# A change to a kernel

A Trainium2 kernel in Tile. Each change is traced through the code before it is run; then its result is given, and at the end why.

## The inputs

From the reference program:

~~~python
D_MODEL = 1024
BATCH = 1
SEQ = 128
DEPTH = 2
DEC_BATCH = 1
DEC_SEQ = 1024
PAST_LEN = 128
GRID_W = 64
HEAD_DIM = 64
N_ATT_HEADS = 4
ATT_WIDTH = N_ATT_HEADS * 2 * HEAD_DIM
N_FOURIER_GROUPS = 4
FOURIER_GROUP_DIM = 64
FOURIER_WIDTH = N_FOURIER_GROUPS * FOURIER_GROUP_DIM
N_GMLP_HEADS = 4
GMLP_HEAD_DIM = 64
GMLP_WIDTH = N_GMLP_HEADS * GMLP_HEAD_DIM
CHUNK = 128
MIX_WIDTH = ATT_WIDTH + FOURIER_WIDTH + GMLP_WIDTH
IN_WIDTH = 4 * ATT_WIDTH + 2 * FOURIER_WIDTH + 3 * GMLP_WIDTH
ROPE_THETA = 10000.0
DEEPNORM_ALPHA = (2.0 * DEPTH) ** 0.25
DEEPNORM_BETA = (8.0 * DEPTH) ** -0.25
LN_EPS = 1e-5
RMS_EPS = 1e-5
BLOCK_Q = 128
kernel_name = 'hybrid_diffattn_fnet_gmlp_flow_step'
_drawn_inputs = setup_inputs
def setup_inputs(seed: int = 0) -> dict:
    key = jax.random.key(seed)
    ks = jax.random.split(key, 20)
    f32 = jnp.float32
    def nrm(k, shape, s):
        return jax.random.normal(k, shape, f32) * s
    return {
        'x_prompt': nrm(ks[0], (BATCH, SEQ, D_MODEL), 1.0),
        'x_sample': nrm(ks[1], (DEC_BATCH, DEC_SEQ, D_MODEL), 1.0),
        'c': nrm(ks[2], (DEC_BATCH, D_MODEL), 1.0),
        'cache_k': nrm(ks[3], (DEC_BATCH, DEPTH, N_ATT_HEADS, PAST_LEN, 2 * HEAD_DIM), 1.0),
        'cache_v': nrm(ks[4], (DEC_BATCH, DEPTH, N_ATT_HEADS, PAST_LEN, 2 * HEAD_DIM), 1.0),
        'c_ctx': nrm(ks[5], (D_MODEL,), 1.0),
        'w_ada': nrm(ks[6], (DEPTH, D_MODEL, 3 * D_MODEL), D_MODEL ** -0.5),
        'b_ada': nrm(ks[7], (DEPTH, 3 * D_MODEL), 0.02),
        'w_in': nrm(ks[8], (DEPTH, D_MODEL, IN_WIDTH), D_MODEL ** -0.5),
        'w_out': nrm(ks[9], (DEPTH, MIX_WIDTH, D_MODEL), DEEPNORM_BETA * MIX_WIDTH ** -0.5),
        'lam_q1': nrm(ks[10], (DEPTH, HEAD_DIM), 0.1),
        'lam_k1': nrm(ks[11], (DEPTH, HEAD_DIM), 0.1),
        'lam_q2': nrm(ks[12], (DEPTH, HEAD_DIM), 0.1),
        'lam_k2': nrm(ks[13], (DEPTH, HEAD_DIM), 0.1),
        'subln_w': 1.0 + nrm(ks[14], (DEPTH, 2 * HEAD_DIM), 0.02),
        'fourier_w': nrm(ks[15], (DEPTH, N_FOURIER_GROUPS, FOURIER_GROUP_DIM, FOURIER_GROUP_DIM), FOURIER_GROUP_DIM ** -0.5),
        'gmlp_ws': nrm(ks[16], (DEPTH, N_GMLP_HEADS, CHUNK, CHUNK), CHUNK ** -0.5),
        'gmlp_bs': nrm(ks[17], (DEPTH, N_GMLP_HEADS, CHUNK), 0.02),
        'ln_g': 1.0 + nrm(ks[18], (DEPTH, D_MODEL), 0.02),
        'ln_b': nrm(ks[19], (DEPTH, D_MODEL), 0.02),
    }
def setup_inputs(seed=0):
    import zlib
    import numpy as np
    out = dict(_drawn_inputs(seed))
    spreads = {}
    factors = {'cache_k': 6.319,
     'cache_v': 5.984,
     'lam_q1': 8.0,
     'lam_k1': 8.0,
     'lam_q2': 5.034,
     'lam_k2': 4.164,
     'subln_w': 8.0,
     'gmlp_bs': 8.0}
    for name, (base, spread) in spreads.items():
        noise = np.random.default_rng([zlib.crc32(name.encode()), seed]).standard_normal(out[name].shape)
        drawn = base * np.exp(spread * noise) if base else spread * noise
        out[name] = __import__('jax').numpy.asarray(drawn.astype(out[name].dtype))
    for name, factor in factors.items():
        out[name] = (out[name] * factor).astype(out[name].dtype)
    return out
~~~

## The kernel

This version passes the check below. Parts that the changes do not touch are left out, as marked.

~~~python
import math
from contextlib import ExitStack
import numpy as np
import concourse.bass as bass
import concourse.tile as tile
from concourse import mybir
from concourse._compat import with_exitstack
F32 = mybir.dt.float32
F32R = mybir.dt.float32r
AF = mybir.ActivationFunctionType
ALU = mybir.AluOpType
AX = mybir.AxisListType
D = 1024
L = 2
H = 4
SEQ_S = 1024
SEQ_P = 128
NT = 9
TOK = 1152
CH = 384
KT = 8
ALPHA = (2.0 * L) ** 0.25
LN_EPS = 1e-5
# ... lines 24 to 34 stand in the diff
    return ap.bitcast(F32)
@with_exitstack
def backbone_step(ctx, tc, xs, xp, cT, w_ada, b_ada, w_in, w_out, ckT, cv, lamv, sub, wf, wsT, bsT,
                  ln_g, ln_b, cst, rope, dft, y_s, y_p, new_k, new_v):
    nc = tc.nc
    pe, dve, act, pool, sp = nc.tensor, nc.vector, nc.scalar, nc.gpsimd, nc.sync
    cp = ctx.enter_context(tc.tile_pool(name="cp", bufs=1))
    hp = ctx.enter_context(tc.tile_pool(name="hp", bufs=1))
    wp = ctx.enter_context(tc.tile_pool(name="wp", bufs=3))
    bp = ctx.enter_context(tc.tile_pool(name="bp", bufs=1))
    st = ctx.enter_context(tc.tile_pool(name="st", bufs=4))
    ps = ctx.enter_context(tc.tile_pool(name="ps", bufs=1, space=bass.MemoryType.PSUM))
    dr = ctx.enter_context(tc.tile_pool(name="dr", bufs=1, space=bass.MemoryType.DRAM))
    def psS(shape=(128, 3, 512), name="S"):
        return ps.tile(list(shape), F32, name=name, tag="S", bufs=2)
    def psM(shape=(128, 512), name="mm"):
        return ps.tile(list(shape), F32, name=name, tag="mm", bufs=2)
    def tW(shape, name="w", dt=F32R):
        return wp.tile(list(shape), dt, name=name, tag="W", bufs=3)
    def tX(shape, name="x", dt=F32):
        tag = X_TAGS.get(name, "X")
        return wp.tile(list(shape), dt, name=name, tag=tag, bufs=X_BUFS[tag])
    def tB(tag, shape, name, dt=F32R):
        return bp.tile(list(shape), dt, name=name, tag=tag, bufs=2)
    def tR(shape=(128, TOK), name="r", dt=F32):
        return bp.tile(list(shape), dt, name=name, tag="R", bufs=3)
    def tP(shape=(128, TOK), name="p", dt=F32):
        return bp.tile(list(shape), dt, name=name, tag="P", bufs=3)
    def tA(shape=(128, 2, NT, 256), name="a", dt=F32R):
        return bp.tile(list(shape), dt, name=name, tag="A", bufs=1)
    def small(shape, name, bufs=3, dt=F32):
        return st.tile(list(shape), dt, name=name, tag=name, bufs=bufs)
    cs = cp.tile([128, 256], F32, name="cs")
    sp.dma_start(cs, cst[:, 0:256])
    ident, onesm = cs[:, 0:128], cs[:, 128:256]
    rp = cp.tile([128, 2, SEQ_S], F32, name="rp")
    epsr = cp.tile([128, 1], F32, name="epsr")
    halfn = cp.tile([128, 1], F32, name="halfn")
    dve.memset(epsr, RMS_EPS)
    dve.memset(halfn, -0.5)
    sel2 = cp.tile([128, 2, 2], F32, name="sel2")
    dve.memset(sel2, 0.0)
# ... lines 77 to 82 stand in the diff
    mix_d = [dr.tile([128, NT, 6, 128], F32, name=f"mix_{l}") for l in range(L)]
# ... lines 84 to 101 stand in the diff
        act.activation(s, s, AF.Exp)
        sb = tX([128, L], "zz")
        sp.dma_start(sb, sub)
        for l in range(L):
            dve.scalar_tensor_tensor(neglam[:, l:l + 1], s[:, L + l:L + l + 1], -LAM_INIT[l], s[:, l:l + 1],
                                     op0=ALU.add, op1=ALU.subtract)
            dve.tensor_scalar(subs[:, l:l + 1], sb[:, l:l + 1], -0.5 * (1.0 - LAM_INIT[l]), None, op0=ALU.mult)
    def mods_bias(l, part):
        ba = tX([2, D], "ba")
        sp.dma_start(ba, b_ada[l, part * D:(part + 1) * D].partition_broadcast(2))
        return ba
    def mods_finish(l, part, acc, ba):
        for n in range(2):
            dve.tensor_tensor(ba[:, n * 512:(n + 1) * 512], acc[n], ba[:, n * 512:(n + 1) * 512], op=ALU.add)
        if part == 2:
            sp.dma_start(gate_d[l], ba)
            return
        pt = psM((128, KT, 2), "modt")
        for kt in range(KT):
            pe.transpose(pt[:, kt, :], ba[:, kt * 128:(kt + 1) * 128], ident[0:2, 0:2])
        if part == 1:
# ... lines 123 to 171 stand in the diff
        for i in range(2):
            dve.bn_stats(bs[:, i], src[:, i * 512:(i + 1) * 512])
        mv = small([128, 2], "mv")
        dve.bn_aggr(mv, bs)
        rs = small([128, 2], "rs")
        dve.tensor_scalar(rs[:, 0:1], mv[:, 1:2], LN_EPS, None, op0=ALU.add)
        pool.tensor_tensor(rs[:, 1:2], rs[:, 0:1], halfn, op=ALU.pow)
        return mv[:, 0:1], rs[:, 1:2]
    def normalize(dst, src, on_act=False):
        mu, rstd = norm_stats(src)
        if on_act:
            nb = small([128, 1], "nb")
            dve.scalar_tensor_tensor(nb, mu, -1.0, rstd, op0=ALU.mult, op1=ALU.mult)
            act.activation(dst, src, AF.Identity, bias=nb, scale=rstd)
# ... lines 186 to 194 stand in the diff
        for c in range(3):
            Hc[c] = hp.tile([128, 2, KT, CH], F32R, name=f"H{c}", tag=f"H{c}", bufs=1)
    def make_h(l, t, xn):
        cnd = 1 if t == 8 else 0
        c, o = t // 3, (t % 3) * 128
        for half in range(2):
            ks = slice(half * 4, half * 4 + 4)
            h32 = tX([128, 4, 128], "h32")
            pt = psS((128, 4, 128), "xt")
            for j in range(4):
                kt = half * 4 + j
                pe.transpose(pt[:, j, :], xn[:, kt * 128:(kt + 1) * 128], ident)
            for j in range(4):
                kt = half * 4 + j
                sc, sh = modT[l][:, 1, kt, cnd:cnd + 1], modT[l][:, 0, kt, cnd:cnd + 1]
                if half == 0 or l:
                    act.activation(h32[:, j], pt[:, j], AF.Identity, bias=sh, scale=sc)
                else:
                    dve.tensor_scalar(h32[:, j], pt[:, j], sc, sh, op0=ALU.mult, op1=ALU.add)
# ... lines 214 to 240 stand in the diff
        z = psM((128, len(ts), 256), "zt")
        for i, t in enumerate(ts):
# ... lines 243 to 253 stand in the diff
        act.activation(tmp, tmp, AF.Ln, bias=1.0)
        act.activation(tmp, tmp, AF.Exp, scale=-1.0)
        dve.tensor_tensor(dst, z, tmp, op=ALU.mult)
    def rotate(z, c, scale, dst, prompt):
        n = CH if c < 2 else 256
        zz = tX([128, CH], "zz")
        sh = tX([128, CH], "sh")
        act.activation(zz, z, AF.Copy, scale=scale)
        if c == 2:
            act.activation(prompt, zz[:, 256:384], AF.Copy)
        sl = slice(c * CH, c * CH + n)
# ... lines 265 to 275 left out
    class KUnit:
        def __init__(self, l, h):
            self.u = (l, U_K + h)
            self.l, self.h = l, h
        def begin(self):
            K = self.K = tB("K", [128, 2, TOK], "K")
            kp = self.kp = small([128, 128], "kp", 2)
            kc = tX([128, 128], "kc")
            sp.dma_start(kc, ckT[self.l, self.h])
            split_k(K, slice(SEQ_S, TOK), kc)
            res["k", self.l, self.h] = K, kp
        def chunk(self, c, z):
            r = rotate(z, c, 1.0, None, self.kp)
            split_k(self.K, slice(c * CH, c * CH + r.shape[1]), r)
            if c == 2:
                sp.dma_start(new_k[self.l, self.h], self.kp)
    class QUnit:
        def __init__(self, l, h):
            self.u = (l, U_Q + h)
            self.key = ("q", l, h)
        def begin(self):
            self.r, self.p = tR(name="qr"), small([128, 128], "qp", 2)
            res[self.key] = self.r, self.p
        def chunk(self, c, z):
            rotate(z, c, 0.125, self.r, self.p)
    class VUnit:
        def __init__(self, l, h):
            self.u = (l, U_V + h)
            self.l, self.h = l, h
        def begin(self):
            V = self.V = tB("V", [128, 2, NT, 128], "V")
            self.vp = small([128, 128], "vp", 2)
            vc = tX([128, 128], "vc")
            sp.dma_start(vc, cv[self.l, self.h])
            act.activation(V[:, 0, 8], vc, AF.Copy)
# ... lines 311 to 319 stand in the diff
            n = 3 if c < 2 else 2
            sl = slice(3 * c, 3 * c + n)
            act.activation(V[:, 0, sl], pt[:, :n], AF.Copy)
            if c == 2:
                act.activation(self.vp, pt[:, 2], AF.Copy)
                sp.dma_start(new_v[self.l, self.h], self.vp)
            dve.tensor_tensor(V[:, 1, sl], pt[:, :n], f(V[:, 0, sl]), op=ALU.subtract)
    class GUnit:
        def __init__(self, l, u, key):
            self.u = (l, u)
            self.key = key
        def begin(self):
            self.gs = res[self.key] = tR(name="gs")
        def chunk(self, c, z):
            silu_to(self.gs[:, c * CH:(c + 1) * CH], z, tX([128, CH], "gt"))
    finished = set()
# ... lines 336 to 373 stand in the diff
            self.debt = 0.0
    def softmax_diff(l, p1, p2, zz, name):
# ... lines 376 to 385 stand in the diff
        act.activation(m, ms, AF.Identity, bias=epsr)
        act.activation(sq[:, :n], m, AF.Ln)
        act.activation(sq[:, :n], sq[:, :n], AF.Exp, scale=-0.5)
        pool.tensor_tensor(m, m, sq[:, :n], op=ALU.mult)
        pool.tensor_tensor(m, m, sq[:, :n], op=ALU.mult)
        pool.tensor_tensor(gs[:, sl], gs[:, sl], sq[:, :n], op=ALU.mult)
        dve.scalar_tensor_tensor(gs[:, sl], m, 3.0, gs[:, sl], op0=ALU.subtract, op1=ALU.mult)
    class Head:
# ... lines 394 to 398 left out
        def pack(self, p):
            qr, qs = self.qr, slice(p * 256, p * 256 + 256)
            Q = self.Q = tX([128, 3, 256], "Q", F32R)
# ... lines 402 to 404 left out
            act.activation(Q[0:64, 1], qr[64:128, qs], AF.Copy)
            pool.tensor_tensor(Q[0:64, 2], qr[0:64, qs], f(Q[0:64, 0]), op=ALU.subtract)
            pool.tensor_tensor(Q[64:128, 2], qr[64:128, qs], f(Q[64:128, 1]), op=ALU.subtract)
            return Q
        def score(self, Q, i, m, zz):
            S, K = psS(), self.K
            ql = slice((i % 2) * 128, (i % 2) * 128 + 128)
            r = slice(64 * m, 64 * m + 64)
# ... lines 413 to 418 stand in the diff
            dve.tensor_reduce(nm, S[:, :, :CH], axis=AX.XY, op=ALU.max, negate=True)
            P = tP(name="P")
            act.activation(P.rearrange("p (c k) -> p c k", c=3), S[:, :, :CH], AF.Exp, bias=nm,
                           accum_out=zz[:, m:m + 1])
            return P
        def transpose(self, i, a):
            if i % 2 == 0:
                self.A = tA()
            T = psS((128, 3, 4, 128), "T")
            ql = slice((i % 2) * 128, (i % 2) * 128 + 128)
            for kt in range(NT):
                pe.transpose(T[:, kt // 3, kt % 3, :], a[:, kt * 128:(kt + 1) * 128], ident)
            hi = self.A[:, 0, :, ql].rearrange("p (c k) q -> p c k q", c=3)
            lo = self.A[:, 1, :, ql].rearrange("p (c k) q -> p c k q", c=3)
            act.activation(hi, T[:, :, 0:3], AF.Copy)
            dve.tensor_tensor(lo, T[:, :, 0:3], f(hi), op=ALU.subtract)
        def values(self, p):
            pv = psS((128, 2, 256), "pv")
            for kt in range(NT):
# ... lines 438 to 520 stand in the diff
                turn = hd, i, p1
    TG = [[0, 1], [2, 3], [4, 5], [6, 7], [8]]
    def local_u(l):
        ug = res["u", l] = tB("V", [128, NT, 256], "ug", F32)
        w = load_w256(l, U_U)
        for ts in TG:
            z = yield from mm_tok(w, ts)
            act.activation(ug[:, ts[0]:ts[-1] + 1], z, AF.Copy)
        w = load_w256(l, U_GM)
        for ts in TG:
            z = yield from mm_tok(w, ts)
            t = tX([128, 2, 256], "gmt")[:, :len(ts)]
            g = tX([128, 2, 256], "gmg")[:, :len(ts)]
            silu_to(g, z, t)
            sl = ug[:, ts[0]:ts[-1] + 1]
            pool.tensor_tensor(sl, sl, g, op=ALU.mult)
    def local_vm(l):
        vm = res["vm", l] = tB("K", [128, NT, 256], "vm", F32)
        w = load_w256(l, U_VM)
        for ts in TG:
# ... lines 541 to 553 left out
            for i in range(n):
                sl = v[:, i // H, (i % H) * 64:(i % H) * 64 + 64]
                dve.tensor_scalar(sl, sl, mv[:, i, 0:1], rs[:, i:i + 1], op0=ALU.subtract, op1=ALU.mult)
    def local_f(l):
        ff = [tX((128, 4, 256), "ff") for _ in range(2)]
        fp = small([128, 1, 256], "fp", 1)
        res["f", l] = ff, fp
        w = load_w256(l, U_F)
        for ts in TG:
            z = yield from mm_tok(w, ts)
            t = ts[0] % 4
            act.activation(fp if ts[0] == 8 else ff[ts[0] // 4][:, t:t + 2], z, AF.Copy)
# ... lines 566 to 595 left out
    def split(hi, lo, src, eng=None):
        act.activation(hi, src, AF.Copy)
        (eng or pool).tensor_tensor(lo, src, f(hi), op=ALU.subtract)
# ... lines 599 to 601 left out
        bd = tX([128, 2, 128], "bd")
        pool.memset(bd, 0.0)
        pw = psS((128, 2, 64), "pw")
        bds = tX([128, 2, 128], "bds")
# ... lines 606 to 611 left out
        bdr = tX([128, 2, 2, 128], "bdr", F32R)
# ... lines 613 to 621 left out
    def local_fourier(l):
# ... lines 623 to 627 left out
        bdr, fo = [], []
# ... lines 629 to 640 left out
        dftp = tX((128, 256), "dftp")
        sp.dma_start(dftp, cst[:, 512:768])
        for j in range(2):
# ... lines 644 to 683 left out
            vs = tX((128, 2, 256), "vs")
# ... lines 685 to 691 left out
    def load_w_out(l):
        wo = {}
        def load(kt, hi, lo):
            raw = tX((128, D), "woraw")
# ... lines 696 to 698 left out
        for kt, tg in ((0, "V"), (1, "K")):
# ... lines 700 to 704 left out
        for i, kt in enumerate((2, 3, 6)):
# ... lines 706 to 708 left out
        t = tB("V", [128, 2, D], "wob")
        load(7, t[:, 0], t[:, 1])
        ta = tA((128, 4, D), "woa")
        for i, kt in enumerate((4, 5)):
            load(kt, ta[:, 2 * i], ta[:, 2 * i + 1])
        return wo
    MIX = (0, 1, 2, 3, 6, 7, 4, 5)
    def out_proj(l, wo):
# ... lines 717 to 729 stand in the diff
            sp.dma_start(x, x1_d[t] if l else (xp if t == 8 else xs[t * 128:(t + 1) * 128]))
            mx = tW((128, 2, KT, 128), "mx")
            split(mx[:, 0, 0:6], mx[:, 1, 0:6], mr, dve if t == 8 else pool)
            for j in range(2):
                split(mx[:, 0, 6 + j], mx[:, 1, 6 + j], F[j][:, t * 128:(t + 1) * 128])
            r = tX((128, D), "rr")
            for n in range(2):
                z = psM((128, 512), "y")
                ns = slice(n * 512, (n + 1) * 512)
                i = 0
                for k, kt in enumerate(MIX):
                    for a, b in PASSES:
                        pe.matmul(z, lhsT=mx[:, a, k, :], rhs=wo[kt][b][:, ns], start=i == 0, stop=i == 23)
# ... lines 743 to 750 stand in the diff
            if l + 1 < L:
                sp.dma_start(x1_d[t], r)
                normalize(x, r, on_act=True)
# ... lines 754 to 779 stand in the diff
        post = Stream(local_gmlp(l))
        fill.gens.append(Units([GUnit(l, U_GF + j, ("gf", l, j)) for j in range(2)]).gen(range(2)))
        fill.fill(1000)
        four = None
        while fill.gens:
            post.fill(700)
            fill.fill(1500)
        post.drain()
        four = Stream(local_fourier(l))
        four.drain()
# ... lines 790 to 795 left out
def _constants():
# ... lines 797 to 810 left out
    rope = np.zeros((128, 2, SEQ_S), np.float32)
# ... lines 812 to 815 left out
        rope[p, 0] = np.cos(ang)
        rope[p, 1] = np.sin(ang) * (1 if half else -1)
# ... lines 818 to 825 left out
    dft = dft.astype(np.float32)
    d = dft.reshape(2, 2, 2, 128, 512).transpose(0, 1, 3, 2, 4).reshape(2, 2, 128, 1024)
    return cst, rope, d
def kernel(**inputs):
    import concourse.bacc as bacc
    from concourse.bass_utils import run_bass_kernel_spmd
    a = {k: np.asarray(v) for k, v in inputs.items()}
    cst, rope, dft = _constants()
# ... lines 834 to 840 stand in the diff
        "w_out": a["w_out"],
        "ckT": a["cache_k"][0].transpose(0, 1, 3, 2),
        "cv": a["cache_v"][0],
        "lamv": np.concatenate([a[n].reshape(-1) for n in ("lam_q1", "lam_q2", "lam_k1", "lam_k2")]).reshape(1, 512),
        "sub": a["subln_w"].T,
        "wf": a["fourier_w"].reshape(L, 2, 128, 64),
        "wsT": a["gmlp_ws"].transpose(0, 3, 1, 2),
        "bsT": a["gmlp_bs"].transpose(0, 2, 1),
        "ln_g": a["ln_g"],
        "ln_b": a["ln_b"],
        "cst": cst,
        "rope": rope,
        "dft": dft,
    }
    outs = {"y_s": (SEQ_S, D), "y_p": (SEQ_P, D), "new_k": (L, H, 128, SEQ_P), "new_v": (L, H, SEQ_P, 128)}
    arrays = {f"in_{k}_dram": np.ascontiguousarray(v) for k, v in arrays.items()}
# ... lines 857 to 865 left out
~~~

## The check

Each version is built for the chip and then run in the instruction-level simulator with its race detector on. The run must end, and the outputs must be finite and agree with the reference within bounds. A version can fail by a data race, a semaphore race, a deadlock, NaN or inf, wrong values, a read of memory that it has not written, or a refusal by the build. The simulator fills memory that was never written with NaN and refuses most reads of bytes that still belong to an earlier tile. Tile gives a tile its slot at its first write; tiles of one tag take their slots in the order in which the code first writes them, while other ready work may be reordered; a deadlock over slots is found when the kernel is built.

## Change 1, to the kernel above

~~~diff
--- before.py
+++ after.py
@@ -24,11 +24,23 @@
 RMS_EPS = 1e-5
 LAM_INIT = [0.8 - 0.6 * math.exp(-0.3 * l) for l in range(L)]
 SWAP = [k ^ 16 for k in range(32)]
+PACE = 2
+SHARE = [1, 1, 1, 1]
 EARLY, LATE = 200, 0
-FILL = [1700, 1700, 1700, 3800]
+MODS_POOL = (1, 5)
+MSTART = 0
+MFILL = 300
+HELD = (4000, 6000, 3800)
+START_X = (1, 1, 1, 0, 1, 1, 1, 3)
+START_W = (0, 0, 1, 2, 0, 0, 0, 0)
+H_POOL = ()
+AFF = 3
+NACT = ()
+NEARLY = 6
+FILL = [1500, 1500, 1700, 3000]
 U_Q, U_K, U_V, U_G, U_F, U_GF, U_U, U_VM, U_GM = 0, 4, 8, 12, 16, 18, 20, 22, 24
-X_TAGS = {"wr": ("wraw", "woraw", "wada", "tabr", "mr"), "z": ("zz", "sh", "gt", "vT", "h32", "gmt", "gmg", "fot", "vs", "bd", "pqp", "ws", "kc", "vc"), "Q": ("Q", "bdr", "wsr"),
-          "sq": ("sq", "wft", "dftp", "msq", "bds")}
+X_TAGS = {"wr": ("wraw", "woraw", "wada", "tabr", "mr", "ba"), "z": ("zz", "sh", "gt", "vT", "gmt", "gmg", "fot", "vs", "bd", "pqp", "ws", "kc", "vc", "Pp", "modacc"), "Q": ("Q", "bdr", "wsr", "h32"),
+          "sq": ("sq", "wft", "dftp", "msq", "bds", "cb", "cs4")}
 X_BUFS = {"wr": 2, "z": 3, "Q": 2, "sq": 3, "X": 2}
 X_TAGS = {n: t for t, names in X_TAGS.items() for n in names}
 def f(ap):
@@ -77,6 +89,7 @@
     for c in range(2):
         dve.memset(sel2[:, c, c:c + 1], 1.0)
     csil = cp.tile([128, KT, 2], F32, name="csil")
+    cb = tX([128, 2, 16], "cb")
     modT = [cp.tile([128, 2, KT, 2], F32, name=f"modT{l}") for l in range(L)]
     gate_d = dr.tile([L, 2, D], F32, name="gate_d")
     x1_d = [dr.tile([128, D], F32, name=f"x1_{t}") for t in range(NT)]
@@ -84,18 +97,19 @@
     neglam = cp.tile([128, L], F32, name="neglam")
     subs = cp.tile([128, L], F32, name="subs")
     def silu_c():
-        c_in = tX([128, KT * 2], "zz")
-        sp.dma_start(c_in, cT)
+        sp.dma_start(cb, cT)
+        c_in = cb[:, 0]
         e = tX([128, KT * 2], "gt")
         t = act.activation(e, c_in, AF.Tanh, scale=0.5)
         with tc.issue_after(t.ins):
             act.preload_act_table_set("natural_log_exp_and_others")
         dve.tensor_scalar(e, e, 0.5, 0.5, op0=ALU.mult, op1=ALU.add)
-        dve.tensor_tensor(csil.rearrange("p k c -> p (k c)"), c_in, e, op=ALU.mult)
+        c2 = csil.rearrange("p k c -> p (k c)")
+        dve.tensor_tensor(c2, c_in, e, op=ALU.mult)
     def small_consts():
-        lt = tX([128, 512], "lamt")
+        lt = tB("K", [128, 512], "lamt", F32)
         sp.dma_start(lt, lamv.partition_broadcast(128))
-        pr = tX([128, 256], "lamp")
+        pr = tB("V", [128, 256], "lamp", F32)
         dve.tensor_tensor(pr, lt[:, 0:256], lt[:, 256:512], op=ALU.mult)
         s = tX([128, 4], "gt")
         dve.tensor_reduce(s, pr.rearrange("p (a d) -> p a d", a=4), axis=AX.X, op=ALU.add)
@@ -123,49 +137,27 @@
             dve.tensor_scalar(modT[l][:, 1], pt, 1.0, None, op0=ALU.add)
         else:
             dve.tensor_copy(modT[l][:, 0], pt)
-    def mods_first():
-        ba = {part: mods_bias(0, part) for part in (1, 0)}
-        acc = {1: [psM((2, 512), "macc") for _ in range(2)]}
-        am = psS((2, 2, 512), "macc")
-        acc[0] = [am[:, 0], am[:, 1]]
-        x0 = []
-        for part, tags in ((1, "AVV"), (0, "KKWW")):
-            src, kt = {}, 0
-            for tg in tags:
-                n = 4 if tg == "A" else 2
-                t = (tA((128, n, D), "wa", F32) if tg == "A" else tW((128, n, D), "wa", F32) if tg == "W"
-                     else tB(tg, (128, n, D), "wa", F32))
-                for i in range(0, n, 2):
-                    k2 = kt + i
-                    sp.dma_start(t[:, i:i + 2], w_ada[0, k2 * 128:(k2 + 2) * 128, part * D:(part + 1) * D]
-                                 .rearrange("(k p) n -> p k n", p=128))
-                    src[k2], src[k2 + 1] = t[:, i], t[:, i + 1]
-                kt += n
-            for kt in range(KT):
-                for n in range(2):
-                    pe.matmul(acc[part][n], lhsT=csil[:, kt, :], rhs=src[kt][:, n * 512:(n + 1) * 512],
-                              start=kt == 0, stop=kt == KT - 1)
-            mods_finish(0, part, acc[part], ba[part])
-            if part == 1:
-                x0 = [load_x0(t) for t in range(3)]
-        return x0
     def mods(l, part):
         acc = [tX([128, D], "macc") for _ in range(2)]
         for kt in range(KT):
             w = tX([128, D], "wada")
             sp.dma_start(w, w_ada[l, kt * 128:(kt + 1) * 128, part * D:(part + 1) * D])
             for c in range(2):
-                with tc.high_priority(offset=-LATE):
-                    if kt == 0:
-                        dve.tensor_scalar(acc[c], w, csil[:, kt, c:c + 1], None, op0=ALU.mult)
-                    else:
-                        dve.scalar_tensor_tensor(acc[c], w, csil[:, kt, c:c + 1], acc[c], op0=ALU.mult, op1=ALU.add)
+                k = csil[:, kt, c:c + 1]
+                if kt == 0:
+                    dve.tensor_scalar(acc[c], w, k, None, op0=ALU.mult)
+                elif c == 1 and kt in MODS_POOL:
+                    act.activation(w, w, AF.Copy, scale=k)
+                    pool.tensor_tensor(acc[c], acc[c], w, op=ALU.add)
+                else:
+                    dve.scalar_tensor_tensor(acc[c], w, k, acc[c], op0=ALU.mult, op1=ALU.add)
             yield 1000
-        mres = psM((2, 512), "mres"), psM((2, 512), "mres")
+        ba = mods_bias(l, part)
+        mres = psS((2, 2, 512), "mres")
         for n in range(2):
             for c in range(2):
-                pe.matmul(mres[n], lhsT=sel2[:, c], rhs=acc[c][:, n * 512:(n + 1) * 512], start=c == 0, stop=c == 1)
-        mods_finish(l, part, mres, mods_bias(l, part))
+                pe.matmul(mres[:, n], lhsT=sel2[:, c], rhs=acc[c][:, n * 512:(n + 1) * 512], start=c == 0, stop=c == 1)
+        mods_finish(l, part, [mres[:, n] for n in range(2)], ba)
         yield 1000
     def norm_stats(src):
         bs = small([128, 2, 6], "bns")
@@ -186,9 +178,11 @@
         else:
             dve.tensor_scalar(dst, src, mu, rstd, op0=ALU.subtract, op1=ALU.mult)
     def load_x0(t):
-        xn = (tR if t % 2 else tP)((128, D), "x0")
+        if t in (5, 6, 8):
+            xn = tX((128, D), "x0") if t == 5 else tB("K" if t == 6 else "V", (128, D), "x0", F32)
+        else:
+            xn = (tR if t % 2 else tP)((128, D), "x0")
         sp.dma_start(xn, xp if t == 8 else xs[t * 128:(t + 1) * 128])
-        normalize(xn, xn)
         return xn
     Hc = {}
     def new_h():
@@ -214,27 +208,114 @@
             hi, lo = Hc[c][:, 0, ks, o:o + 128], Hc[c][:, 1, ks, o:o + 128]
             act.activation(hi, h32, AF.Copy)
             pool.tensor_tensor(lo, h32, f(hi), op=ALU.subtract)
-    def load_unit(l, u, hi, lo):
-        raw = tX([128, KT, 128], "wraw")
+    def make_h_pair(l, c, kp, xs3):
+        h32 = tX([128, 2, CH], "h32")
+        if c == 1 and kp % 2 == 0:
+            pts = [psM((128, CH), "xt") for _ in range(2)]
+        else:
+            pt = psS((128, 2, 512), "xt")
+            pts = [pt[:, 0, :CH], pt[:, 1, :CH]]
+        for j in range(2):
+            kt = 2 * kp + j
+            pt = pts[j]
+            for i, xn in enumerate(xs3):
+                pe.transpose(pt[:, i * 128:(i + 1) * 128], xn[:, kt * 128:(kt + 1) * 128], ident)
+            for cnd, sl in ((0, slice(0, 256 if c == 2 else CH)), (1, slice(256, CH))):
+                if cnd == 0 or c == 2:
+                    sc, sh = modT[l][:, 1, kt, cnd:cnd + 1], modT[l][:, 0, kt, cnd:cnd + 1]
+                    if j and c >= AFF:
+                        dve.tensor_scalar(h32[:, j, sl], pt[:, sl], sc, sh, op0=ALU.mult, op1=ALU.add)
+                    else:
+                        act.activation(h32[:, j, sl], pt[:, sl], AF.Identity, bias=sh, scale=sc)
+        ks = slice(2 * kp, 2 * kp + 2)
+        hi, lo = Hc[c][:, 0, ks], Hc[c][:, 1, ks]
+        act.activation(hi, h32, AF.Copy)
+        (pool if c * 4 + kp in H_POOL else dve).tensor_tensor(lo, h32, f(hi), op=ALU.subtract)
+    def start(proj):
+        raw = [hp.tile([128, 3, KT, 256], F32, name="wa", tag=f"H{c}", bufs=1) for c in (1, 2)]
+        raw.append(tA((128, 2, KT, 256), "wa", F32))
+        raw = [r[:, i] for r in raw for i in range(r.shape[1])]
+        xn = []
+        Hc[0] = hp.tile([128, 2, KT, CH], F32R, name="H0", tag="H0", bufs=1)
+        z = psS(name="z")
+        def project(q):
+            for kt in (2 * q, 2 * q + 1):
+                for i in range(3):
+                    for n, (a, b) in enumerate(((0, 0), (0, 1), (1, 0))):
+                        pe.matmul(z[:, i, :CH], lhsT=proj.w[i][:, a, kt, :], rhs=Hc[0][:, b, kt, :],
+                                  start=kt == 0 and n == 0, stop=kt == KT - 1 and n == 2)
+        for q in range(4):
+            cols = slice(q * 256, q * 256 + 256)
+            for part in (1, 0):
+                b = 2 * q + 1 - part
+                w = raw[b]
+                sp.dma_start(w, w_ada[0, :, part * D + q * 256:part * D + q * 256 + 256].rearrange("(k p) n -> p k n", p=128))
+                if b == 1:
+                    small_consts()
+                for _ in range(START_X[b]):
+                    xn.append(load_x0(len(xn)))
+                    if len(xn) <= NEARLY:
+                        normalize(xn[-1], xn[-1], on_act=len(xn) in NACT)
+                for _ in range(START_W[b]):
+                    proj.load_to(proj.loaded, "wraw2" if proj.loaded else "wraw")
+                acc = psM((2, 256), "macc")
+                for kt in range(KT):
+                    pe.matmul(acc, lhsT=csil[:, kt, :], rhs=w[:, kt], start=kt == 0, stop=kt == KT - 1)
+                sb = tX([2, 256], "modacc")
+                act.activation(sb, acc, AF.Copy)
+                pt = psM((128, 2, 2), "modt")
+                for j in range(2):
+                    pe.transpose(pt[:, j], sb[:, j * 128:(j + 1) * 128], ident[0:2, 0:2])
+                bias = cb[:, 1, part * KT + 2 * q:part * KT + 2 * q + 2].unsqueeze(2).to_broadcast([128, 2, 2])
+                dve.scalar_tensor_tensor(modT[0][:, part, 2 * q:2 * q + 2], pt, float(part), bias,
+                                         op0=ALU.add, op1=ALU.add)
+            make_h_pair(0, 0, q, xn[:3])
+            if q:
+                project(q - 1)
+                proj.units[q - 1].begin()
+        project(3)
+        sp.dma_start(rp, rope)
+        for c in (1, 2):
+            Hc[c] = hp.tile([128, 2, KT, CH], F32R, name=f"H{c}", tag=f"H{c}", bufs=1)
+        late = []
+        for i in range(NEARLY, 6):
+            normalize(xn[i], xn[i], on_act=i + 1 in NACT)
+        for kp in range(4):
+            make_h_pair(0, 1, kp, xn[3:6])
+            if kp < 3:
+                late.append(proj.units[kp].chunk(0, z[:, kp, :CH]))
+        for g in late:
+            if g:
+                g()
+        for _ in proj.gen(range(0, 3), together=True, chunks=(1,)):
+            pass
+        for i in range(max(NEARLY, 6), 9):
+            normalize(xn[i], xn[i], on_act=i + 1 in NACT)
+        for kp in range(4):
+            make_h_pair(0, 2, kp, xn[6:9])
+    def load_unit(l, u, hi, lo, eng=pool, name="wraw"):
+        raw = tX([128, KT, 128], name)
         sp.dma_start(raw, w_in[l, u].rearrange("p (k m) -> p k m", k=KT))
         act.activation(hi, raw, AF.Copy)
-        pool.tensor_tensor(lo, raw, f(hi), op=ALU.subtract)
-    def load_w128(l, u):
+        eng.tensor_tensor(lo, raw, f(hi), op=ALU.subtract)
+    def load_w128(l, u, name="wraw"):
         w = tW([128, 2, KT, 128], "w128")
-        load_unit(l, u, w[:, 0], w[:, 1])
+        load_unit(l, u, w[:, 0], w[:, 1], name=name)
         return w
     def load_w256(l, u):
         whi, wlo = tW([128, KT, 256], "whi"), tW([128, KT, 256], "wlo")
         for j in range(2):
-            load_unit(l, u + j, whi[:, :, j * 128:(j + 1) * 128], wlo[:, :, j * 128:(j + 1) * 128])
+            load_unit(l, u + j, whi[:, :, j * 128:(j + 1) * 128], wlo[:, :, j * 128:(j + 1) * 128], dve if j else pool)
         return whi, wlo
-    def mm_dims(w, c):
+    def mm_dims(w, c, late=None):
         z = psM((128, CH), "z")
         n = 0
         for kt in range(KT):
             for a, b in ((0, 0), (0, 1), (1, 0)):
                 pe.matmul(z, lhsT=w[:, a, kt, :], rhs=Hc[c][:, b, kt, :], start=n == 0, stop=n == 23)
                 n += 1
+            if kt == 3 and late:
+                late()
             yield 486
         return z
     def mm_tok(w, ts):
@@ -243,11 +324,16 @@
             c, o = t // 3, (t % 3) * 128
             n = 0
             for kt in range(KT):
-                for a, b in ((0, 0), (0, 1), (1, 0)):
+                for a in range(2):
                     pe.matmul(z[:, i, :], lhsT=Hc[c][:, a, kt, o:o + 128],
-                              rhs=w[b][:, kt, :], start=n == 0, stop=n == 23)
+                              rhs=w[0][:, kt, :], start=n == 0, stop=False)
                     n += 1
-                yield 327
+                yield 218
+            for kt in range(KT):
+                pe.matmul(z[:, i, :], lhsT=Hc[c][:, 0, kt, o:o + 128],
+                          rhs=w[1][:, kt, :], start=False, stop=kt == KT - 1)
+                if kt % 2:
+                    yield 218
         return z
     def silu_to(dst, z, tmp):
         act.activation(tmp, z, AF.Exp, scale=-1.0)
@@ -311,9 +397,11 @@
             pool.tensor_tensor(V[:, 1, 8], vc, f(V[:, 0, 8]), op=ALU.subtract)
             res["v", self.l, self.h] = V, self.vp
         def chunk(self, c, z):
-            V = self.V
             vT = tX([128, CH], "vT")
             act.activation(vT, z, AF.Copy)
+            return lambda: self.turn(c, vT)
+        def turn(self, c, vT):
+            V = self.V
             pt = psM((128, 3, 128), "vt")
             for j in range(3):
                 pe.transpose(pt[:, j], vT[:, j * 128:(j + 1) * 128], ident)
@@ -336,38 +424,52 @@
     class Units:
         def __init__(self, units):
             self.units, self.w, self.loaded = units, {}, 0
-        def load_to(self, i):
+        def load_to(self, i, name="wraw"):
             while self.loaded <= min(i, len(self.units) - 1):
-                self.w[self.loaded] = load_w128(*self.units[self.loaded].u)
+                self.w[self.loaded] = load_w128(*self.units[self.loaded].u, name)
                 self.loaded += 1
-        def gen(self, which, together=False):
+        def gen(self, which, together=False, chunks=(0, 1, 2)):
+            late = None
             for g in ([which] if together else [[i] for i in which]):
                 self.load_to(g[-1])
-                for i in g:
-                    self.units[i].begin()
-                for c in range(3):
+                if chunks[0] == 0:
                     for i in g:
-                        z = yield from mm_dims(self.w[i], c)
-                        self.units[i].chunk(c, z)
-                        if c == 0 and i == g[0]:
+                        self.units[i].begin()
+                for c in chunks:
+                    for i in g:
+                        z = yield from mm_dims(self.w[i], c, late)
+                        with tc.high_priority(offset=LATE):
+                            late = self.units[i].chunk(c, z)
+                        if c == chunks[0] and i == g[0]:
                             self.load_to(g[-1] + 1)
                         yield 0
-                for i in g:
+                for i in g if chunks[-1] == 2 else ():
                     del self.w[i]
                     finished.add(self.units[i].u)
+            if late:
+                late()
     class Stream:
         def __init__(self, *gens):
-            self.gens, self.debt = list(gens), 0.0
+            self.gens, self.debt, self.clock = list(gens), 0.0, 0.0
+        def step(self):
+            try:
+                ns = next(self.gens[0])
+                self.debt -= ns
+                self.clock += ns
+            except StopIteration:
+                self.gens.pop(0)
         def fill(self, ns):
             self.debt += ns
             while self.gens and self.debt > 0:
-                try:
-                    self.debt -= next(self.gens[0])
-                except StopIteration:
-                    self.gens.pop(0)
+                self.step()
+            if not self.gens:
+                self.debt = 0.0
+        def reach(self, time):
+            while self.gens and self.clock < time:
+                self.step()
         def until(self, *units):
             while self.gens and not finished.issuperset(units):
-                self.debt = min(self.debt, 0.0)
+                self.debt = 0.0
                 self.fill(1)
         def drain(self):
             self.fill(float("inf"))
@@ -376,10 +478,12 @@
         rz = small([128, 2], "rz")
         dve.reciprocal(rz, zz)
         pool.tensor_scalar(p2, p2, rz[:, 1:2], neglam[:, l:l + 1], op0=ALU.mult, op1=ALU.mult)
-        dve.scalar_tensor_tensor(p1, p1, rz[:, 0:1], p2, op0=ALU.mult, op1=ALU.add)
-    def finish_o(l, o, ms, n, gs, sl):
+        return dve.scalar_tensor_tensor(p1, p1, rz[:, 0:1], p2, op0=ALU.mult, op1=ALU.add)
+    def square_o(o, n):
         sq = tX([128, 256], "sq")
         act.activation(sq[:, :n], o, AF.Square)
+        return sq
+    def finish_o(l, o, ms, sq, n, gs, sl):
         pe.matmul(ms, lhsT=onesm, rhs=sq[:, :n], start=True, stop=True)
         dve.scalar_tensor_tensor(gs[:, sl], o, subs[:, l:l + 1], gs[:, sl], op0=ALU.mult, op1=ALU.mult)
         m = tX([128, 256], "msq")[:, :n]
@@ -413,6 +517,7 @@
             for n in range(3):
                 pe.matmul(S[:, n, :CH], lhsT=Q[:, m, ql], rhs=K[:, m, n * CH:(n + 1) * CH],
                           start=True, stop=False)
+            for n in range(3):
                 pe.matmul(S[:, n, :CH], lhsT=Q[r, 2, ql], rhs=K[r, m, n * CH:(n + 1) * CH],
                           start=False, stop=True)
             nm = small([128, 1], "nm", 4)
@@ -438,83 +543,98 @@
                 for e, (a, b) in enumerate(((0, 0), (0, 1), (1, 0))):
                     pe.matmul(pv[:, 0, :], lhsT=self.V[:, a, kt, :], rhs=self.A[:, b, kt, :],
                               start=kt == 0 and e == 0, stop=kt == 8 and e == 2)
-            finish_o(self.l, pv[:, 0, :], pv[:, 1, :], 256, self.gs, slice(p * 256, (p + 1) * 256))
+            sq = square_o(pv[:, 0], 256)
+            return lambda: finish_o(self.l, pv[:, 0], pv[:, 1], sq, 256, self.gs, slice(p * 256, (p + 1) * 256))
         def store(self):
             sp.dma_start(mix_d[self.l][:, :, self.h, :], self.gs.rearrange("p (t k) -> p t k", t=NT))
         def prompt(self):
             l = self.l
             nm = small([128, 2], "nmp", 2)
             zz = small([128, 2], "zzp", 2)
-            P = self.qp, self.kp
-            S = [None, None]
+            P = tX([128, 2, 128], "Pp")
             for m in range(2):
-                S[m] = psM((128, 128), "sp")
+                S = psM((128, 128), "sp")
                 r = slice(64 * m, 64 * m + 64)
-                pe.matmul(S[m], lhsT=self.qp[r, :], rhs=self.kp[r, :], start=True, stop=True)
-                dve.tensor_reduce(nm[:, m:m + 1], S[m], axis=AX.X, op=ALU.max, negate=True)
-                if m == 0:
-                    yield 1
-            for m in range(2):
-                act.activation(P[m], S[m], AF.Exp, bias=nm[:, m:m + 1], accum_out=zz[:, m:m + 1])
-            yield 1
-            softmax_diff(l, P[0], P[1], zz, "p")
+                pe.matmul(S, lhsT=self.qp[r, :], rhs=self.kp[r, :], start=True, stop=True)
+                dve.tensor_reduce(nm[:, m:m + 1], S, axis=AX.X, op=ALU.max, negate=True)
+                act.activation(P[:, m], S, AF.Exp, bias=nm[:, m:m + 1], accum_out=zz[:, m:m + 1])
+                yield 0.5 * PACE
+            softmax_diff(l, P[:, 0], P[:, 1], zz, "p")
+            yield 0.5 * PACE
             pt = psM((128, 128), "atp")
-            pe.transpose(pt, P[0], ident)
-            aT = P[1]
+            pe.transpose(pt, P[:, 0], ident)
+            aT = self.qp
             act.activation(aT, pt, AF.Copy)
-            yield 1
+            yield 0.5 * PACE
             pv = psM((128, 2, 128), "pvp")
             pe.matmul(pv[:, 0], lhsT=self.vp, rhs=aT, start=True, stop=True)
-            finish_o(l, pv[:, 0], pv[:, 1], 128, self.gs, slice(SEQ_S, TOK))
-    STEPS = 28
+            sq = square_o(pv[:, 0], 128)
+            yield 0.5 * PACE
+            finish_o(l, pv[:, 0], pv[:, 1], sq, 128, self.gs, slice(SEQ_S, TOK))
     def attention(l, fill):
         hd = Qn = None
         turn = None
         done = None
         side = Stream()
+        free = [0.0, 0.0]
+        def place(ns, held):
+            fill.reach(free.pop(0))
+            free.append(fill.clock + held)
+            fill.clock += ns
         for n in range(8 * H + 2):
             h, i = min(n // 8, H - 1), n % 8
             if n < 8 * H:
                 if i == 0:
-                    fill.until((l, U_K + h), (l, U_Q + h))
+                    fill.until((l, U_K + h), (l, U_Q + h), (l, U_V + h))
                     hd = Head(l, h)
                     Qn = hd.pack(0)
                 if i % 2 == 0:
                     Q = Qn
                 zz = small([128, 2], "zz2", 4)
+                place(960, HELD[0])
                 with tc.high_priority(offset=EARLY):
                     p1 = hd.score(Q, i, 0, zz)
-                side.fill(1)
-                yield h
+                with tc.high_priority(offset=EARLY):
+                    side.fill(1)
+                yield h, 0
+                place(960, HELD[0])
                 with tc.high_priority(offset=EARLY):
                     p2 = hd.score(Q, i, 1, zz)
                 if i % 2 == 0 and i < 6:
                     Qn = hd.pack(i // 2 + 1)
-                side.fill(1)
-                yield h
+                with tc.high_priority(offset=EARLY):
+                    side.fill(1)
+                yield h, 1
             if done:
                 if done[1] == 0:
-                    fill.until((l, U_V + done[0].h), (l, U_G + done[0].h))
+                    fill.until((l, U_G + done[0].h))
                     done[0].begin_values()
+                place(2900, HELD[1])
                 with tc.high_priority(offset=EARLY):
-                    done[0].values(done[1])
+                    finish = done[0].values(done[1])
+                with tc.high_priority(offset=EARLY):
+                    side.fill(1)
+                yield h, 2
+                with tc.high_priority(offset=EARLY):
+                    finish()
                 if done[1] == 0:
                     side.gens.append(done[0].prompt())
                 if done[1] == 3:
-                    side.drain()
+                    with tc.high_priority(offset=EARLY):
+                        side.drain()
                     done[0].store()
                 done = None
-                side.fill(1)
-                yield h
             if turn:
                 th, ti, ta = turn
+                place(960, HELD[2])
                 with tc.high_priority(offset=EARLY):
                     th.transpose(ti, ta)
                 if ti % 2 == 1:
                     done = th, ti // 2
                 turn = None
-                side.fill(1)
-                yield h
+                with tc.high_priority(offset=EARLY):
+                    side.fill(1)
+                yield h, 3
             if n < 8 * H:
                 with tc.high_priority(offset=EARLY):
                     softmax_diff(l, p1, p2, zz, "s")
@@ -717,13 +837,13 @@
         gate = tR((128, D), "gate")
         ln = tB("K", [128, 2, D], "ln", F32)
         lng, lnb = ln[:, 0], ln[:, 1]
-        sp.dma_start(gate, gate_d[l, 1:2, :].partition_broadcast(128))
+        sp.dma_start(gate, gate_d[l, 0:1, :].partition_broadcast(128))
         sp.dma_start(lng, ln_g[l:l + 1].partition_broadcast(128))
         sp.dma_start(lnb, ln_b[l:l + 1].partition_broadcast(128))
         F = [res.pop(("F", l, j)) for j in range(2)]
         if l + 1 < L:
             new_h()
-        for t in (8, 0, 1, 2, 3, 4, 5, 6, 7):
+        for t in (0, 1, 2, 3, 4, 5, 8, 6, 7):
             mr = tX((128, 6, 128), "mr")
             sp.dma_start(mr, mix_d[l][:, t])
             x = tP((128, D), "xr")
@@ -743,8 +863,9 @@
                         i += 1
                 dve.tensor_tensor(r[:, ns], z, gate[:, ns], op=ALU.mult)
                 dve.scalar_tensor_tensor(r[:, ns], x[:, ns], ALPHA, r[:, ns], op0=ALU.mult, op1=ALU.add)
-            if t == 8:
-                sp.dma_start(gate, gate_d[l, 0:1, :].partition_broadcast(128))
+            if t in (5, 8):
+                c = 1 if t == 5 else 0
+                sp.dma_start(gate, gate_d[l, c:c + 1, :].partition_broadcast(128))
             normalize(r, r, on_act=True)
             pool.tensor_tensor(r, r, lng, op=ALU.mult)
             dve.tensor_tensor(r, r, lnb, op=ALU.add)
@@ -754,26 +875,26 @@
                 make_h(l + 1, t, x)
             else:
                 sp.dma_start(y_p if t == 8 else y_s[t * 128:(t + 1) * 128], r)
-    silu_c()
-    new_h()
-    x0 = mods_first()
-    for t in range(NT):
-        make_h(0, t, x0[t] if t < 3 else load_x0(t))
-        if t == 2:
-            small_consts()
-            sp.dma_start(rp, rope)
-    for l in range(L):
+    def projection(l):
         units = []
         for h in range(H):
-            units += [KUnit(l, h), QUnit(l, h), VUnit(l, h), GUnit(l, U_G + h, ("g", l, h))]
-        proj = Units(units)
-        fill = Stream(proj.gen(range(0, 3), together=True), proj.gen(range(3, 4 * H)),
-                      local_u(l), local_vm(l), local_f(l))
+            units += [KUnit(l, h), VUnit(l, h), QUnit(l, h), GUnit(l, U_G + h, ("g", l, h))]
+        return Units(units)
+    silu_c()
+    proj = projection(0)
+    start(proj)
+    for l in range(L):
+        if l:
+            proj = projection(l)
+        fill = Stream(proj.gen(range(0, 3), together=True, chunks=(0, 1, 2) if l else (2,)), proj.gen(range(3, 4 * H)),
+                      local_vm(l), local_u(l), local_f(l))
         extra = [mods(l, 2)] + ([mods(l + 1, 0), mods(l + 1, 1)] if l + 1 < L else [])
         extra = Stream(*extra)
-        for h in attention(l, fill):
-            fill.fill(FILL[h])
-            extra.fill(300)
+        with tc.manual_schedule(engines={mybir.EngineType.PE}):
+            for n, (h, step) in enumerate(attention(l, fill)):
+                fill.fill(FILL[h] * SHARE[step])
+                if n >= MSTART:
+                    extra.fill(MFILL)
         extra.drain()
         fill.drain()
         wo = load_w_out(l)
@@ -834,7 +955,8 @@
     arrays = {
         "xs": a["x_sample"][0],
         "xp": a["x_prompt"][0],
-        "cT": np.stack([a["c"][0], a["c_ctx"]], -1).reshape(KT, 128, 2).transpose(1, 0, 2).reshape(128, 16),
+        "cT": np.stack([np.stack([a["c"][0], a["c_ctx"]], -1).reshape(KT, 128, 2).transpose(1, 0, 2).reshape(128, 16),
+                        a["b_ada"][0, :2 * D].reshape(16, 128).T], 1),
         "w_ada": a["w_ada"],
         "b_ada": a["b_ada"].reshape(L, 1, 3 * D)[:, 0],
         "w_in": a["w_in"].reshape(L, KT, 128, 26, 128).transpose(0, 3, 2, 1, 4).reshape(L, 26, 128, 1024),
~~~

### Trace

1. Hunks in order.
- Constants: `ba` moves from tag X to wr; `h32` from z to Q; `Pp`, `modacc` join z; `cb`, `cs4` join sq (3 slots). New pacing constants.
- `cb = tX([128, 2, 16], "cb")` declared; `silu_c` loads `cT` into it. `lamt` moves to tag K, `lamp` to tag V.
- `mods_first` removed. `mods` scales `w` in place on ScalarE for kt 1, 5; `mres` becomes one S tile.
- `load_x0`: t 5, 6, 8 go to X, K, V; `normalize` moves out.
- `make_h_pair` and `start` added: raw weights in H1, H2, A; `z` in S; `macc`, `modt`, `xt` in mm or S.
- `load_unit`/`load_w128` take a name; "wraw2" is unlisted, so tag X. `mm_dims` calls `late`; `mm_tok` reorders passes.
- `VUnit.chunk` defers `turn`; `gen` takes `chunks`; `Stream` gains a clock.
- `square_o` split from `finish_o`; `score` splits its loop; `prompt` uses `Pp`, yields 1.0.
- `attention`: `place`, deferred `finish`.
- `out_proj`: tile order and gate reloads.
- Main: unit order K, V, Q, G; `manual_schedule` on PE; `cT` gains biases.

2. Biases and shapes in `start`. Host `cT` is [128, 2, 16], matching `cb`. `cb[:, 1, part*8+2q ...]` holds `b_ada[0, (part*8+kt)*128+p]`, and `pt[:, j]` holds column `q*256+j*128+p`, kt = 2q+j. `(pt + part) + bias` gives 1+scale for part 1 and shift for part 0; one PSUM input only. `raw` has 3+3+2 views; b = 2q+1-part runs 0..7. H tiles are 3·8·256·4 = 24576 B, equal to 2·8·384·4; the A tile is 16384 B against 18432 B. `cb` is last read at b=7, before any `sq` tile is written. Indices agree.

3. SBUF slots in `start`. START_X sums to 9: x0..x2 at b=0,1,2, then x3 (b=4), x4, x5, x6-8 (b=7). But `make_h_pair(0, 0, q, xn[:3])` first runs after b=1, at q=0, when `xn` holds only x0 and x1 (START_X[0]+START_X[1] = 2). Question: does q=0 transpose three tiles?

4. Following step 3. `for i, xn in enumerate(xs3)` runs i=0,1 at q=0, so `pt[:, 0:256]` is written for kt 0 and 1. With c=0 the slice is `slice(0, 256 if c == 2 else CH)` = 0:384, so `act.activation(h32[:, j, sl], pt[:, sl], ...)` reads columns 256:384 of both banks of the `xt` S tile. No instruction writes them in that tile. Is b ordered otherwise? part=1 gives b=2q, part=0 gives b=2q+1; at q=0, b=0 loads x0, b=1 loads x1. `_ in range(START_X[b])` is 1 each. x2 arrives at b=2 (q=1). `xn[:3]` on a two-element list returns two elements without error. No printed line closes the gap.

5. What the bytes hold. S has two slots. `z = psS(name="z")` is first written in `project(0)`, at q=1, after this `xt`. `silu_c`, `small_consts` and the b=0,1 work use only mm in PSUM. So `xt` at q=0 is the first S tile written, and columns 256:384 at offsets 0 and 512 have never been written: the read is of unwritten PSUM. Should it be let through, NaN enters `h32[:, :, 256:384]`, `Hc[0][:, :, 0:2, 256:384]`, and every projection of tokens 256..383; the keys spread it to all sample outputs. The fault is in the traced program, so it holds on every schedule.

6. Could the build stop earlier on slots? S: xt(q0), xt(q1), z, xt(q2), xt(q3); z holds one slot, the `xt` tiles rotate through the other, each released by its ScalarE reads. For c=1: kp0 mm×2, kp1 S, kp2 mm×2, kp3 S; z is released after chunk kp=2. Tag P: x0, x2, x4; tag R: x1, x3, `qr` (begin at q=3, first written at kp=2), x7 (b=7, written earlier). At kp=2 `qr` needs a fourth R slot; x1 was released after q=3's transposes, so it is free. `units[q-1].begin()` covers K, V, Q. Tag K: lamt, K, x6: two live after lamt's release. Tag V: lamp, V, x8 likewise. Tag X: wraw2 twice at b=3, released by their splits, then x5. W: three `w128`; `load_to(3)` in the c=1 `gen` comes after unit 0's chunk, while w0..w2 live until c=2. The fourth tile's first write is a ScalarE copy waiting for w0's c=2 matmuls, which need later ScalarE work; Tile may reorder ready work, and the earlier code had the same `load_to(g[-1] + 1)` at c == 0 with the same shape of wait, where no other W tile was written in between. Here too none is. `Hc[1]`, `Hc[2]` wait for raw b0-2 and b3-5 matmuls, all earlier. No cycle appears.

7. Deferred `turn`. In `start`, `late` holds V's `vT` (tag z) through Q's rotate (`zz`, `sh`): three slots, enough; further lines of `rotate` are left out. In `gen`, `late()` fires at kt=3 of the next unit, whose `z` holds one mm slot while `vt` takes the other. With order K, V, Q, the last V turn runs inside Q's matmuls, and `until` waits for Q too, so V is complete when the head starts.

8. Attention under `manual_schedule`. `pv` stays live across `yield h, 2`; the fill may take S for `mres`, one slot, released without `pv`. `prompt` holds `pvp` in mm over one yield while fill may hold `z`; a `vt` in that window needs a third mm slot, with `z` and `pvp` both awaiting later PE instructions. `prompt` is appended at n=8h+3 after `finish()`; each yield is 1.0, each `side.fill(1)` one step: n+0 step 3 (m0), next steps 0 (m1), 1 (softmax), 3 (transpose), then 0 (`pv`), 1 (`finish_o`). One `fill.fill` and a `reach` lie between the last two. Whether a turn lands there depends on pacing; possible, not shown.

9. PSUM groups. `score`: three banks, one start each, so the split loop keeps one group per bank. `mm_tok`: i=1 starts after i=0's group ends; the Trainium skill, "PSUM — Partial Sum Buffer", states a start clears bits, not data, so `z[:, 0]` survives. `mres[:, n]` sit in separate banks. `project` uses bank i per unit.

10. `mods` and `out_proj`. `w` is scaled at c=1 after c=0 has read it; Tile tracks that write-after-read. `ba` in wr follows released `wada` tiles. Gate: row 0 for t 0..5, row 1 loaded after t=5 for t=8, row 0 again for 6, 7. Correct.

11. Weighing. Step 4's read of unwritten PSUM at q=0 is certain and is the first suspicious access at run time; step 8's slot deadlock is only possible, though it would surface at build. NaN would be the form if the read is not refused. The forecast is a failure by reading unwritten memory.

Verdict before the run: it reads memory that it has not written, or goes out of bounds (chance of passing: 6 in 100).

### Result

The version read memory that it had not written, or went out of bounds.

~~~text
RuntimeError: Attempt to read data for psum tensor xt_183 (id: 6) accessed memory that's partially uninitialized
~~~

## Trying a fix

Steps 3 and 4 found it: `xt_183` is the `xt` tile of `make_h_pair(0, 0, 0, xn[:3])`, short of `x2`. `START_X` must sum to 3 over b=0 and 1; moving b=2's load to b=1 supplies this and keeps the paired transposes.

~~~diff
--- before.py
+++ after.py
@@ -32,5 +32,5 @@
 MFILL = 300
 HELD = (4000, 6000, 3800)
-START_X = (1, 1, 1, 0, 1, 1, 1, 3)
+START_X = (1, 2, 0, 0, 1, 1, 1, 3)
 START_W = (0, 0, 1, 2, 0, 0, 0, 0)
 H_POOL = ()
~~~

With three tiles in `xn` at q=0, the transposes fill columns 0:384 of both `xt` halves before ScalarE reads them. The sum stays 9, and x3 to x8 keep their places, so the slices `xn[3:6]` and `xn[6:9]` stay full and tags P and R keep their order. The build already ended once, so a slot deadlock is unlikely. A later race or wrong value that this read hid is the remaining risk. Chance of passing: 86 in 100.

The patched version passed the check.

The run confirms that a third tile by b=1 removes the refusal and that no later fault shows; it was not run on a chip. The patch cures the fault and adds no ordering beyond the wait of the q=0 transposes for x2, whose data they need. It gives up only the later place of x2's load and of its `normalize`; the load is now issued ahead of b=2's weights. "must sum to 3 over b=0 and 1" is too strict: at least 3 satisfies the slice `xn[:3]`. No other printed place needs mending.

## Why change 1 failed

Every column that a float `act.activation` such as this one reads of a tile needs an earlier write in that tile; the rule comes from the check and the message. Before the change, `make_h` took one given tile and transposed into every block of its `xt` tile before reading it, so no count table stood between loads and reads. A chip would be harmed too (not run): tokens 256..383 would lack their input for kt 0 and 1, and the Trainium skill, "PSUM — Partial Sum Buffer", states that PSUM keeps earlier contents.

The trace in hindsight. The forecast before the first run was right. Steps 3 to 5 decided it, and they hold. Steps 6 and 7 rested partly on left-out `rotate` lines and on reordering by Tile. The first result already settles the slot deadlock that step 8 left open: the build ended without finding one. It also settles step 11's doubt: the read was refused before any NaN could appear. The patched version then passed the whole check, so the rest of the change shows no fault there.

To carry over. When loads are spread over loop trips by a count table such as `START_X`, sum the table up to the first consumer and compare it with the length a slice like `xn[:3]` is assumed to have, since a short list slices silently while the read width stays fixed.
